# A change to a kernel

A Trainium2 kernel in Tile. Each change is traced through the code before it is run; then its result is given, and at the end why.

## The reference

~~~python
import numpy as np
def setup_inputs():
    batch, heads, seq, dim = (8, 12, 1024, 64)
    return {'Q': np.random.randn(batch, heads, seq, dim).astype(np.float32), 'K': np.random.randn(batch, heads, seq, dim).astype(np.float32), 'V': np.random.randn(batch, heads, seq, dim).astype(np.float32), 'stride': 64}
def reference(Q: np.ndarray, K: np.ndarray, V: np.ndarray, stride: int) -> np.ndarray:
    batch, heads, seq, dim = Q.shape
    scale = 1.0 / np.sqrt(dim)
    result = np.zeros_like(V)
    for i in range(seq):
        attend_positions = np.arange(0, seq, stride)
        q = Q[:, :, i:i + 1, :].copy()
        k = K[:, :, attend_positions, :].copy()
        v = V[:, :, attend_positions, :].copy()
        scores = np.einsum('bhqd,bhkd->bhqk', q, k) * scale
        weights = np.exp(scores - np.max(scores, axis=-1, keepdims=True))
        weights = weights / (np.sum(weights, axis=-1, keepdims=True) + 1e-10)
        result[:, :, i, :] = np.einsum('bhqk,bhkd->bhqd', weights, v)[:, :, 0, :]
    return result.astype(np.float32)
import numpy as _np_drawn
_drawn = setup_inputs
def setup_inputs():
    _np_drawn.random.seed(228257001)
    return _drawn()
~~~

## The kernel

This version passes the check below.

~~~python
import dataclasses
import math
from contextlib import ExitStack
import concourse.bass as bass
import concourse.tile as tile
from concourse import bass_utils, mybir
from concourse._compat import with_exitstack
FP32 = mybir.dt.float32
BF16 = mybir.dt.bfloat16
I16 = mybir.dt.int16
I32 = mybir.dt.int32
AF = mybir.ActivationFunctionType
ALU = mybir.AluOpType
def _ap_with(ap: bass.AP, new_ap, extra_offset: int = 0) -> bass.AP:
    return dataclasses.replace(
        ap, ap=[list(p) for p in new_ap], offset=ap.offset + extra_offset
    )
def _copy(nc, out: bass.AP, in_: bass.AP):
    sides = [
        mybir.BassSymbolicTensorAccessPattern(
            ap=side.ap, dtype=side.dtype, bass_ap=side,
            is_dma=True, for_custom_bir_dma=True,
        )
        for side in (in_, out)
    ]
    return nc.sync.add_instruction(
        mybir.InstDMACopy(
            name=nc.get_next_instruction_name(), engine=mybir.EngineType.SP,
            ins=sides[:1], outs=sides[1:], queue="qSPDynamicHW",
            mode="Copy",
        )
    )
class Program:
    ENGINES = ("PE", "DVE", "ACT", "POOL", "SP")
    def __init__(self, nc, tc):
        self.nc, self.tc, self.ops = nc, tc, []
        self.writer, self.readers = {}, {}
        self.leads = []
    def lead(self, engine, fn):
        self.leads.append((engine, fn))
    def op(self, engine, fn, reads=(), writes=(), after=(), lane=None, gate=None, gates=(), times=1, looped=False, last=False):
        i = len(self.ops)
        deps, own = set(after), set()
        for k in reads:
            deps.add(self.writer.get(k))
            own.add(self.writer.get(k))
        for k in writes:
            deps.update(self.readers.get(k, ()))
            deps.add(self.writer.get(k))
            own.add(self.writer.get(k))
        deps.discard(None)
        for k in reads:
            self.readers.setdefault(k, []).append(i)
        for k in writes:
            self.writer[k], self.readers[k] = i, []
        self.ops.append(dict(
            engine=engine, fn=fn, lane=lane or engine, deps=deps, own=own,
            gate=gate, gates=gates, times=times, last=last, looped=looped,
        ))
        return i
    def plan(self):
        known = {e: {} for e in self.ENGINES}
        before = {e: {} for e in self.ENGINES}
        signals = set()
        carriers = {}
        for i, o in enumerate(self.ops):
            if o["gate"]:
                carriers.setdefault(o["gate"], []).extend([i] * o["times"])
        def learn(e, d):
            for k, v in self.ops[d]["done"].items():
                known[e][k] = max(known[e].get(k, -1), v)
        for i, o in enumerate(self.ops):
            e, waits, gate_waits = o["engine"], [], list(o["gates"])
            for gate, n in o["gates"]:
                assert carriers[gate][n - 1] < i, (i, gate, n)
                learn(e, carriers[gate][n - 1])
            for d in sorted(o["deps"], reverse=True):
                p = self.ops[d]
                if p["lane"] == e and (e == "PE" or d not in o["own"]):
                    continue
                if known[e].get(p["lane"], -1) >= d:
                    continue
                assert not o["looped"], ("needs more gates", i, e, d, p["lane"])
                while d is not None and self.ops[d]["gate"]:
                    later = (j for j in range(d + 1, i) if self.ops[j]["lane"] == p["lane"])
                    d = next(later, None)
                if d is None:
                    raise AssertionError(("nothing behind the gate", i, e, p["gate"]))
                else:
                    waits.append(d)
                learn(e, d)
            o["waits"], o["gates"] = waits, gate_waits
            signals.update(waits)
            done = dict(known[e])
            if o["lane"] == e:
                for k, v in before[e].items():
                    done[k] = max(done.get(k, -1), v)
                before[e] = done
            done[o["lane"]] = i
            o["done"] = done
        counts = {}
        for i, o in enumerate(self.ops):
            transfer = o["lane"] != o["engine"]
            o["step"] = 16 if transfer else int(i in signals or o["engine"] == "PE" or o["last"])
            if o["gate"]:
                assert not transfer and i not in signals, (i, o)
                o["step"] = 0
            assert o["step"] or o["gate"] or not o["looped"], (i, o)
            if o["step"]:
                counts[o["lane"]] = counts.get(o["lane"], 0) + o["step"]
            o["count"] = counts.get(o["lane"], 0)
        return counts, list(carriers)
    def emit(self, loop):
        nc = self.nc
        engines = {
            "PE": nc.tensor, "DVE": nc.vector, "ACT": nc.scalar,
            "POOL": nc.gpsimd, "SP": nc.sync,
        }
        counts, names = self.plan()
        sems = {lane: nc.alloc_semaphore(f"at_{lane}") for lane in counts}
        gates = {name: nc.alloc_semaphore(f"gate_{name}") for name in names}
        leads = [fn() for _, fn in self.leads]
        with self.tc.tile_critical(sync_engine=mybir.EngineType.DVE, no_gpsimd_drain=True) as section:
            for e in ("ACT", "DVE", "POOL"):
                engines[e].addr_align(128, max_nops=0)
            begun = False
            for o in self.ops:
                if o["looped"]:
                    if not begun:
                        loop(sems, gates)
                        begun = True
                    continue
                for gate, n in o["gates"]:
                    assert o["engine"] == "PE" and not begun
                    engines[o["engine"]].wait_ge(gates[gate], n)
                for d in o["waits"]:
                    p = self.ops[d]
                    engines[o["engine"]].wait_ge(sems[p["lane"]], p["count"])
                r = o["fn"]()
                if o["gate"]:
                    r.then_inc(gates[o["gate"]], o["times"])
                elif o["step"]:
                    r.then_inc(sems[o["lane"]], o["step"])
            nc.sync.wait_ge(sems["ACT"], counts["ACT"])
        for r in leads:
            self.tc.declare_no_dep(section, r.ins, reason="ScalarE's next step is behind them")
        stores = [(sems[lane], n) for lane, n in counts.items() if lane.startswith("out")]
        return stores, [*sems.values(), *gates.values()]
@with_exitstack
def kernel_body(
    ctx: ExitStack,
    tc: tile.TileContext,
    Q: bass.AP,
    K: bass.AP,
    V: bass.AP,
    stride: int,
    out: bass.AP,
):
    nc = tc.nc
    B, H, S, D = Q.shape
    NK = S // stride
    scale = 1.0 / math.sqrt(D)
    P = 128
    HG = 4
    NG = B * H // HG
    NC = NG // 2
    SD = S * D
    TURN = 2
    assert B * H == NG * HG and S == 1024 and D == 64 and NK == 16 and NG % TURN == 0
    BUFS = 18
    RUNS = {0: 2, 2: 4, 6: 4, 10: 4, 14: 4, 18: 2, 20: 2, 22: 1}
    ENDS = {g + n - 1: (g, n) for g, n in RUNS.items()}
    sb = ctx.enter_context(tc.tile_pool(name="sb", bufs=1))
    ps = ctx.enter_context(tc.tile_pool(name="ps", bufs=1, space=bass.MemoryType.PSUM))
    edge = sb.tile([P, 32], FP32, name="edge")
    q_all = sb.tile([P, BUFS, 32 * D], FP32, name="q_all")
    qn = [q_all[:, i] for i in range(BUFS)]
    k_raw = sb.tile([P, NC, D], FP32, name="k_raw")
    k_bf, k_r = [sb.tile([P, NC, D], BF16, name=f"k_half{i}") for i in range(2)]
    v_raw = sb.tile([P, NC, D], FP32, name="v_raw")
    qb = [sb.tile([P, 32 * D], BF16, name=f"qb{i}") for i in range(2)]
    qt = [sb.tile([P, 32 * D], BF16, name=f"qt{i}") for i in range(2)]
    identity = sb.tile([P, P], BF16, name="identity")
    sel = sb.tile([P, 2], FP32, name="sel")
    k_t = sb.tile([P, NG + 2, 2, 4 * NK], BF16, name="k_t")
    v_all = sb.tile([P, NG + 3, 4, D], BF16, name="v_all")
    top = [sb.tile([P, 32], FP32, name=f"top{i}") for i in range(2)]
    low = sb.tile([P, 32, NK], FP32, name="low")
    ex = [sb.tile([P, 32, NK], FP32, name=f"ex{i}") for i in range(2)]
    total = [sb.tile([P, 32], FP32, name=f"total{i}") for i in range(2)]
    rec = [sb.tile([P, 32], FP32, name=f"rec{i}") for i in range(2)]
    wt_all = sb.tile([P, 2, 32, NK], BF16, name="wt_all")
    wt = [wt_all[:, i] for i in range(2)]
    wb_all = sb.tile([P, 2, 8, P], BF16, name="wb_all")
    wb = [wb_all[:, i] for i in range(2)]
    sc_ps = [ps.tile([P, 512], FP32, name=f"sc{i}") for i in range(2)]
    tp_ps = [ps.tile([P, 8, D], BF16, name=f"tp{i}") for i in range(2)]
    o_ps = ps.tile([P, 4, 512], FP32, name="o")
    prog = Program(nc, tc)
    op = prog.op
    def load(g):
        n = 32
        op("SP", lambda: _copy(
            nc, qn[g % BUFS],
            _ap_with(Q, [[HG * SD // n, n], [1, HG * SD // n]], g * HG * SD),
        ), writes=[f"qn{g % BUFS}{h}" for h in range(2)], lane=f"q{g % BUFS}")
    kv_src = [[stride * D, P], [2 * HG * SD, NC], [1, D]]
    def load_rows(name, tile_, src, lane):
        op("SP", lambda: nc.sync.dma_start(tile_, _ap_with(src, kv_src)),
           writes=[name], lane=lane)
    FIRST = NC - 1
    prog.lead("SP", lambda: nc.sync.dma_start(k_raw, _ap_with(K, kv_src)))
    prog.lead("ACT", lambda: nc.scalar.copy(k_bf[:, 0:FIRST], k_raw[:, 0:FIRST]))
    load(0)
    load_rows("v_raw", v_raw, V, "v")
    for g in range(1, BUFS):
        load(g)
    op("POOL", lambda: nc.gpsimd.memset(identity, 0.0), writes=["identity"])
    op("POOL", lambda: nc.gpsimd.affine_select(
        out=identity, in_=identity, compare_op=ALU.not_equal, fill=1.0, base=0,
        pattern=[[-1, P]], channel_multiplier=1,
    ), reads=["identity"], writes=["identity"])
    op("DVE", lambda: nc.vector.memset(k_t, 0.0),
       writes=[f"k_t{c}{s}" for c in range(2) for s in range(4)])
    op("DVE", lambda: nc.vector.memset(wt_all, 0.0), writes=["wt0", "wt1"])
    op("DVE", lambda: nc.vector.memset(wb_all, 0.0),
       writes=[f"wb{i}{a}" for i in range(2) for a in range(2)])
    op("DVE", lambda: nc.vector.tensor_reduce(
        out=sel, in_=identity.rearrange("p (q h k) -> p h q k", h=2, k=NK),
        op=ALU.max, axis=mybir.AxisListType.XY,
    ), reads=["identity"], writes=["sel"])
    op("POOL", lambda: nc.gpsimd.memset(v_all.rearrange("p g s d -> p (g s d)").bitcast(FP32), 0.0),
       writes=[f"v{c}{a}{b}{m}" for c in range(2) for a in range(2) for b in range(2) for m in range(2)] + ["none"])
    def key_rows():
        op("ACT", lambda: nc.scalar.copy(k_bf[:, FIRST:], k_raw[:, FIRST:]), writes=["k_bf"])
        op("DVE", lambda: nc.vector.transpose(
            k_r.rearrange("p n d -> p (n d)").bitcast(I32),
            k_bf.rearrange("p n d -> p (n d)").bitcast(I32),
        ), reads=["k_bf"], writes=["k_r"])
    def keys(c, h, engine):
        src, dst = 32 * (2 * c + h // 2), 32 * h
        col = NK * h
        fn = {"DVE": nc.vector.tensor_copy, "ACT": nc.scalar.copy}[engine]
        op(engine, lambda: fn(
            k_t[dst : dst + 32, c : NG : 2, :, col : col + NK],
            k_r[src : src + 32].rearrange(
                "p n (a k f) -> p a n f k", a=2, f=2
            )[:, h % 2],
        ), reads=["k_r"], writes=[f"k_t{c}{h}"])
    parts = (slice(0, 2), slice(2, NC))
    apart = []
    def values(c, a, b, m, engine="POOL"):
        src, dst, part = 32 * (2 * c + b), 32 * (2 * a + b), parts[m]
        fn = {"POOL": nc.gpsimd.tensor_copy, "ACT": nc.scalar.copy}[engine]
        op(engine, lambda: fn(
            v_all[dst : dst + 32, 3 + c + 2 * part.start : 3 + c + 2 * part.stop - 1 : 2, 2 * a + b],
            v_raw[src : src + 32, part],
        ), reads=["v_raw"] + apart * (engine == "POOL"), writes=[f"v{c}{a}{b}{m}"])
        if engine == "POOL":
            apart[:] = [f"v{c}{a}{b}{m}"]
    half = 16 * D
    def cast(g, shared):
        q, b = qn[g % BUFS], qb[g % 2]
        if shared:
            op("ACT", lambda: nc.scalar.copy(b[:, half:], q[:, half:]),
               reads=[f"qn{g % BUFS}1"], writes=[f"qb{g % 2}1"])
            op("POOL", lambda: nc.gpsimd.tensor_copy(out=b[:, 0:half], in_=q[:, 0:half]),
               reads=[f"qn{g % BUFS}0"] + apart, writes=[f"qb{g % 2}0"])
            apart[:] = [f"qb{g % 2}0"]
        else:
            op("POOL", lambda: nc.gpsimd.tensor_copy(out=b, in_=q),
               reads=[f"qn{g % BUFS}{h}" for h in range(2)] + apart,
               writes=[f"qb{g % 2}{h}" for h in range(2)])
            apart[:] = [f"qb{g % 2}0"]
    def transpose(g):
        k_in = {0: "0", 1: "1"}.get(g)
        words = qt[g % 2].bitcast(I32)
        if g >= NG:
            op("DVE", lambda: nc.vector.memset(edge[:, g - NG : g - NG + 1], 0.0), gate="turned")
            return
        op("DVE", lambda: nc.vector.transpose(
            _ap_with(words, [words.ap[0], [1, 2], [D, 16], [2, 32]]), qb[g % 2].bitcast(I32),
        ), reads=[f"qb{g % 2}0", f"qb{g % 2}1"] + [f"k_t{k_in}{h}" for h in range(4) if k_in],
           writes=[f"qt{g % 2}"], gate="turned")
    def score_products(g, k):
        for i in range(8):
            for f in range(2):
                r = nc.tensor.matmul(
                    sc_ps[g % 2][:, 64 * i : 64 * i + 64],
                    lhsT=_ap_with(qt[g % 2], [qt[g % 2].ap[0], [2, P]], extra_offset=2 * P * i + f),
                    rhs=k_t[:, k, f], start=f == 0, stop=f == 1,
                )
        return r
    def scores(g):
        op("PE", None, reads=[f"qt{g % 2}"] + [f"k_t{g % 2}{h}" for h in range(4)],
           writes=[f"sc{g % 2}"], gates=[("turned", g + 1)], looped=True)
    def largest(g):
        s = sc_ps[g % 2].rearrange("p (t k) -> p t k", k=NK)
        m = top[g % 2]
        op("DVE", lambda: nc.vector.tensor_reduce(
            out=m, in_=s, op=ALU.max, axis=mybir.AxisListType.X,
        ), reads=[f"sc{g % 2}"], writes=[f"top{g % 2}"])
        op("DVE", lambda: nc.vector.tensor_tensor(
            out=low, in0=s, in1=m.unsqueeze(2).to_broadcast([P, 32, NK]), op=ALU.subtract,
        ), reads=[f"sc{g % 2}", f"top{g % 2}"], writes=["low"])
    def raise_(g):
        op("ACT", lambda: nc.scalar.activation(
            out=ex[g % 2], in_=low, func=AF.Exp, bias=0.0, scale=scale,
        ), reads=["low"], writes=[f"ex{g % 2}"])
    def sums(g):
        op("DVE", lambda: nc.vector.tensor_reduce(
            out=total[g % 2], in_=ex[g % 2], op=ALU.add, axis=mybir.AxisListType.X,
        ), reads=[f"ex{g % 2}"], writes=[f"total{g % 2}"])
        op("DVE", lambda: nc.vector.reciprocal(rec[g % 2], total[g % 2]),
           reads=[f"total{g % 2}"], writes=[f"rec{g % 2}"])
    def weights(g):
        op("POOL", lambda: nc.gpsimd.tensor_tensor(
            out=wt[g % 2], in0=ex[g % 2],
            in1=rec[g % 2].unsqueeze(2).to_broadcast([P, 32, NK]), op=ALU.mult,
        ), reads=[f"ex{g % 2}", f"rec{g % 2}"] + [k for k in apart if k[0] == "v"], writes=[f"wt{g % 2}"], gate="weighted")
    def turn_products(g):
        for c in range(4):
            r = nc.tensor.transpose(
                tp_ps[g % 2][:, 2 * c : 2 * c + 2].rearrange("p a b -> p (a b)"),
                wt[g % 2][:, 8 * c : 8 * c + 8].rearrange("p t k -> p (t k)"), identity,
            )
        return r
    def turn(g):
        op("PE", None, reads=[f"wt{g % 2}", "identity"], writes=[f"tp{g % 2}"],
           gates=[("weighted", g + 1)] if g >= 0 else [], looped=True)
    def spread(g):
        for a in range(2):
            op("ACT", lambda a=a: nc.scalar.activation(
                out=wb[g % 2][:, :, 64 * a : 64 * a + 64], in_=tp_ps[g % 2],
                func=AF.Copy, scale=sel[:, a : a + 1],
            ), reads=[f"tp{g % 2}", "sel"], writes=[f"wb{g % 2}{a}"], gate="free" if a and not g else None)
    def output_products(g, k):
        for c in range(4):
            for u in range(2):
                r = nc.tensor.matmul(
                    _ap_with(
                        o_ps, [o_ps.ap[0], [128, 2], [256, 2], [1, D]],
                        extra_offset=512 * c + D * u,
                    ),
                    lhsT=wb[g % 2][:, 2 * c + u],
                    rhs=v_all[:, k].rearrange("p s d -> p (s d)"), start=True, stop=True,
                )
        return r
    def outputs(g):
        last = g == NG - 1
        op("PE", (lambda: output_products(g, g + 3)) if last else None, reads=[f"wb{g % 2}0", f"wb{g % 2}1"] + [
               f"v{g % 2}{a}{b}{int(g >= 4)}" if 0 <= g < NG else "none" for a in range(2) for b in range(2)
           ], writes=["o"], gates=[("free", g + 1)] if g >= 0 and not last else [], looped=not last)
    def evict(g):
        to = qn[g % BUFS].rearrange("p (b c x d) -> p c b (x d)", b=2, c=4, d=D)
        op("ACT", lambda: nc.scalar.copy(
            to, o_ps.rearrange("p c (b x) -> p c b x", b=2)
        ), reads=["o"], writes=[f"qn{g % BUFS}{n}" for n in range(2)], gate="free" if g < NG - 2 else None,
           last=g == NG - 1)
    def send(g, n):
        return _copy(
            nc,
            _ap_with(out, [[16 * D, P], [2 * SD, 2 * n], [1, 16 * D]], g * HG * SD),
            _ap_with(qn[g % BUFS], [q_all.ap[0], [1, 1], [1, 32 * n * D]]),
        )
    def store(g, n):
        op("SP", lambda: send(g, n), lane=f"out{g % BUFS}",
           reads=[f"qn{i % BUFS}{h}" for i in range(g, g + n) for h in range(2)])
    def idle(i):
        scores(i)
        turn(i - 2)
        outputs(i - 3)
    key_rows()
    for h in range(4):
        keys(0, h, "DVE")
    cast(0, True)
    transpose(0)
    for h in range(4):
        keys(1, h, "ACT")
    for c in range(2):
        for a in range(2):
            for b in range(2):
                values(c, a, b, 0)
    cast(1, True)
    idle(0)
    largest(0)
    raise_(0)
    transpose(1)
    idle(1)
    cast(2, True)
    sums(0)
    weights(0)
    early = dict(
        cast=(0, 1, 2), transpose=(0, 1), scores=(0, 1), largest=(0,), raise_=(0,), sums=(0,),
        weights=(0,),
    )
    small, large = [[(c, a, b, m) for c in range(2) for a in range(2) for b in range(2)] for m in range(2)]
    VALUES = {0: [(*q, "ACT") for q in large[:2]], 1: [(*q, "ACT") for q in large[2:4]]}
    VALUES.update((i + 2, [large[4 + i]]) for i in range(4))
    turns = (NG + 2) // TURN
    late = list(range(BUFS, NG))
    def queue(g):
        if g not in ENDS:
            return
        first, n = ENDS[g]
        store(first, n)
        while late and late[0] - BUFS <= g:
            load(late.pop(0))
    def at(i, stage, lag):
        g = i - lag
        if g in early.get(stage, ()):
            return
        if stage == "transpose" and 0 <= g < NG + 2:
            transpose(g)
        elif stage == "scores" and 0 <= g < NG + 2:
            scores(g)
        elif stage == "weights" and 0 <= g < NG:
            weights(g)
        elif stage == "turn" and 0 <= g < NG:
            turn(g)
        elif stage == "out" and -1 <= g < NG:
            outputs(g)
        elif stage == "spread" and 0 <= g < NG:
            spread(g)
        elif stage == "evict" and 0 <= g < NG:
            evict(g)
        elif stage == "cast" and 0 <= g < NG:
            cast(g, False)
        elif stage == "values" and g in VALUES:
            for q in VALUES[g]:
                values(*q)
        elif 0 <= g < NG and stage in stages:
            stages[stage](g)
    stages = dict(sums=sums, largest=largest, raise_=raise_, queue=queue)
    ORDER = "transpose0 cast-1 turn3 spread3 sums2 values2 weights2 out4 largest1 evict4 scores0 raise_1 queue5".split()
    for i in range(1, NG + 5):
        for step in ORDER:
            name = step.rstrip("-0123456789")
            at(i, name, int(step[len(name):]))
    def pe_stream(sems, gates):
        pe = nc.tensor
        done = sems["PE"]
        pe.sem_inc(gates["weighted"], 2)
        pe.sem_inc(gates["free"], 3)
        with pe.Fori(0, turns) as turn_:
            for j in range(TURN):
                i = turn_ * TURN + j
                pe.wait_ge(gates["turned"], j + 1)
                score_products(j, i).then_inc(done, 1)
                pe.wait_ge(gates["weighted"], j + 1)
                turn_products(j).then_inc(done, 1)
                pe.wait_ge(gates["free"], j + 1)
                output_products(j + 1, i).then_inc(done, 1)
            for name in ("turned", "weighted", "free"):
                pe.sem_inc(gates[name], -TURN)
    pending, sems = prog.emit(pe_stream)
    with tc.tile_critical(sync_engine=mybir.EngineType.Pool, no_gpsimd_drain=True) as landed:
        for sem, n in pending:
            nc.gpsimd.wait_ge(sem, n)
        nc.clear_and_free_semaphores(sems)
    tc.no_sync_barrier()
    end = send(NG - 1, 1)
    tc.declare_no_dep(end.ins, landed, reason="waits for the older stores alone")
_INS = ['Q', 'K', 'V', 'stride']
_OUTS = [((8, 12, 1024, 64), 'float32')]
_NUMBERS = {'stride': 64}
def kernel(**inputs):
    import numpy as _np
    import concourse.bacc as _bacc
    import concourse.tile as _tile
    from concourse import mybir as _mybir
    from concourse.bass_utils import run_bass_kernel_spmd as _run
    nc = _bacc.Bacc("TRN2", target_bir_lowering=False, num_devices=1)
    arrays, args = {}, []
    for name in _INS:
        if name in _NUMBERS:
            args.append(_NUMBERS[name])
            continue
        a = _np.ascontiguousarray(inputs[name])
        if a.dtype.kind in "iu":
            a = a.astype(_np.int64)
        arrays[f"in_{name}_dram"] = a
        args.append(nc.dram_tensor(f"in_{name}_dram", a.shape, _mybir.dt.from_np(a.dtype), kind="ExternalInput").ap())
    for i, (shape, dtype) in enumerate(_OUTS):
        dt = _mybir.dt.from_np(_np.dtype(dtype))
        args.append(nc.dram_tensor(f"out_{i}_dram", shape, dt, kind="ExternalOutput").ap())
    with _tile.TileContext(nc) as tc:
        kernel_body(tc, *args)
    r = _run(nc, [arrays], core_ids=[0])
    got = tuple(r.results[0][f"out_{i}_dram"] for i in range(len(_OUTS)))
    return got[0]
~~~

## The check

Each version is built for the chip and then run in the instruction-level simulator with its race detector on. The run must end, and the outputs must be finite and agree with the reference within bounds. A version can fail by a data race, a semaphore race, a deadlock, NaN or inf, wrong values, a read of memory that it has not written, or a refusal by the build. The simulator fills memory that was never written with NaN and refuses most reads of bytes that still belong to an earlier tile. Tile gives a tile its slot at its first write; tiles of one tag take their slots in the order in which the code first writes them, while other ready work may be reordered; a deadlock over slots is found when the kernel is built.

## Change 1, to the kernel above

~~~diff
--- before.py
+++ after.py
@@ -35,9 +35,6 @@
     def __init__(self, nc, tc):
         self.nc, self.tc, self.ops = nc, tc, []
         self.writer, self.readers = {}, {}
-        self.leads = []
-    def lead(self, engine, fn):
-        self.leads.append((engine, fn))
     def op(self, engine, fn, reads=(), writes=(), after=(), lane=None, gate=None, gates=(), times=1, looped=False, last=False):
         i = len(self.ops)
         deps, own = set(after), set()
@@ -119,8 +116,7 @@
         counts, names = self.plan()
         sems = {lane: nc.alloc_semaphore(f"at_{lane}") for lane in counts}
         gates = {name: nc.alloc_semaphore(f"gate_{name}") for name in names}
-        leads = [fn() for _, fn in self.leads]
-        with self.tc.tile_critical(sync_engine=mybir.EngineType.DVE, no_gpsimd_drain=True) as section:
+        with self.tc.tile_critical(sync_engine=mybir.EngineType.SP, no_gpsimd_drain=True):
             for e in ("ACT", "DVE", "POOL"):
                 engines[e].addr_align(128, max_nops=0)
             begun = False
@@ -142,8 +138,6 @@
                 elif o["step"]:
                     r.then_inc(sems[o["lane"]], o["step"])
             nc.sync.wait_ge(sems["ACT"], counts["ACT"])
-        for r in leads:
-            self.tc.declare_no_dep(section, r.ins, reason="ScalarE's next step is behind them")
         stores = [(sems[lane], n) for lane, n in counts.items() if lane.startswith("out")]
         return stores, [*sems.values(), *gates.values()]
 @with_exitstack
@@ -208,9 +202,7 @@
     def load_rows(name, tile_, src, lane):
         op("SP", lambda: nc.sync.dma_start(tile_, _ap_with(src, kv_src)),
            writes=[name], lane=lane)
-    FIRST = NC - 1
-    prog.lead("SP", lambda: nc.sync.dma_start(k_raw, _ap_with(K, kv_src)))
-    prog.lead("ACT", lambda: nc.scalar.copy(k_bf[:, 0:FIRST], k_raw[:, 0:FIRST]))
+    load_rows("k_raw", k_raw, K, "k")
     load(0)
     load_rows("v_raw", v_raw, V, "v")
     for g in range(1, BUFS):
@@ -232,7 +224,7 @@
     op("POOL", lambda: nc.gpsimd.memset(v_all.rearrange("p g s d -> p (g s d)").bitcast(FP32), 0.0),
        writes=[f"v{c}{a}{b}{m}" for c in range(2) for a in range(2) for b in range(2) for m in range(2)] + ["none"])
     def key_rows():
-        op("ACT", lambda: nc.scalar.copy(k_bf[:, FIRST:], k_raw[:, FIRST:]), writes=["k_bf"])
+        op("ACT", lambda: nc.scalar.copy(k_bf, k_raw), reads=["k_raw"], writes=["k_bf"])
         op("DVE", lambda: nc.vector.transpose(
             k_r.rearrange("p n d -> p (n d)").bitcast(I32),
             k_bf.rearrange("p n d -> p (n d)").bitcast(I32),
~~~

### Trace

1. The hunks in order.
 - `Program.__init__` loses `self.leads` and the method `lead`.
 - `emit` loses `leads = [fn() ...]`. The section's `sync_engine` goes from `DVE` to `SP`, and the name `section` goes.
 - The loop `for r in leads: self.tc.declare_no_dep(section, ...)` goes.
 - In `kernel_body`, `FIRST` and both `prog.lead` calls go. `load_rows("k_raw", k_raw, K, "k")` becomes op 0, on a new lane `k` with a new semaphore `at_k`.
 - `key_rows` copies all of `k_raw` into `k_bf` on ACT and declares `reads=["k_raw"]`.

2. Names. The removed ones are `leads`, `lead`, `section` and `FIRST`. The printed code used `FIRST` in the second `prog.lead` and in the `key_rows` copy, both replaced. `section` was used only in the removed loop; the later `declare_no_dep(end.ins, landed, ...)` uses `landed`, still bound by the Pool section. No dangling name is left.

3. Does the K load cover `k_raw`? The destination is `k_raw`, [128, 12, 64] fp32, and the source pattern is `[[stride * D, P], [2 * HG * SD, NC], [1, D]]`. With stride 64 and D 64 the partition step is 4096, so 128 partitions span 524288 elements. The second step is 2*4*65536 = 524288, times 12 = 6291456, which equals 96*65536. Every row lands inside K and every byte of `k_raw` is written. The transfer is plain fp32 on the SP queue, with no cast or transpose, so it suits HWDGE.

4. Is the read of `k_raw` ordered after the load? In `op`, op 0 sets `self.writer["k_raw"] = 0`. The ACT copy then gets `deps = {0}`; `deps.discard(None)` removes None only, so index 0 survives. In `plan`, `p["lane"]` is `k`, `e` is `ACT`, so the same-lane skip is not taken. `known["ACT"].get("k", -1) >= 0` is -1 >= 0, false. The op has no gate, so the `while` does not move `d`, and `waits.append(0)` follows. A value of 0 is not treated as None by `if d is None`. So a wait is planned.

5. The number waited for. Op 0 has lane `k` different from engine `SP`, so `transfer` is true, `step` is 16 and `count` is 16. `emit` issues `dma_start(...).then_inc(sems["k"], 16)` and, on ACT, `wait_ge(sems["k"], 16)`. The Trainium skill's DMA page says only the full 16 means all data has landed, and that two DMAs in flight sharing a semaphore can break such a wait. Lane `k` carries one DMA only, so 16 is met by that load alone.

6. The downstream of `k_bf`. The DVE transpose declares `reads=["k_bf"]`, so it waits on `at_ACT` for the copy, which is in `signals` and so has step 1. Previously this one wait had to cover the lead copy of columns 0 to 10 as well; now a single copy writes all 12 columns, all 128 partitions, fp32 to bf16, SBUF to SBUF. The transpose reads exactly [128, 768] bf16 viewed as I32, all of it written. The operand is legal for ScalarE.

7. Do shifted indices upset the plan? The extra op moves every other index up by one, and all relations are by index order. `carriers[gate][n - 1] < i` compares shifted with shifted. The assertion `"needs more gates"` applies to looped PE ops, whose dependencies are `qt`, `k_t`, `sc`, `wt`, `identity`, `tp`, `wb`, `v`, `none` and `o`; none names `k_raw` or lane `k`. The ACT op gained one wait and `done` maps gained one entry, which can only add knowledge. First trip `scores(0)` still learns from `transpose(0)`, a middle one from its own carrier, the last likewise.

8. Could the new ACT wait close a cycle? SP issues op 0 before `load(0)` and needs nothing for it: no prior reader of `k_raw`. ACT's first instruction waits for `at_k`, DVE waits for ACT, and SP's first 18 Q loads have no waits. Later loads wait on stores' lanes and evictions, as the numbering of `late` shows, all behind op 0 in SP order. No cycle arises.

9. Semaphore count. Lanes are 18 `q`, one `v`, one `k`, four engines, and out lanes 0, 2, 6, 10, 14, 4, so 30, plus three gates: 33 against 256 per core. `at_k` is in `sems`, so it is among those cleared at the end.

10. Entry of the section under `sync_engine=SP`. Nothing touching these tiles is emitted before the section now; the leads were the only such instructions. So the removed `declare_no_dep` has no edge left to lift, and no engine can meet unfinished outside work on entry.

11. Exit of the section. How `tile_critical` joins its engines is not printed. What is printed: SP ends with `nc.sync.wait_ge(sems["ACT"], counts["ACT"])`. The final ACT op is `evict(23)`, marked `last`, so it carries the last count. It waits for the final `outputs` on PE, which PE issues after its Fori, behind the last `sem_inc(gates[name], -TURN)`. A hub on SP therefore signals after PE's loop and after every gate carrier that PE waited for, DVE's edge memsets for `turned` at NG and NG+1 and Pool's weights among them.

12. Is the clear in the second section ordered with waits? Question: can `clear_and_free_semaphores` meet SP's own wait? With SP as the hub, the section's end comes after that wait in SP's own stream, a later point than any DVE instruction. `pending` covers the older stores, each `out` lane to its final count. `at_k` reached 16 and was consumed by ACT's first instruction, far before `evict(23)`. No pending wait on any semaphore is left.

13. The closing `send(NG - 1, 1)`. It reads `qn[23 % 18]`, that is slot 5, written by `evict(23)`. It sits on SP after the wait for ACT's full count, and the exemption from `landed` drops only the older stores. Ordered.

14. Weighing. The riskiest new access is ACT's full read of `k_raw`; `reads=["k_raw"]` together with the count of 16 on a lane of its own closes it. The moved hub is the one part whose mechanism is unseen, but SP finishes last of the engines there and nothing precedes the section. The forecast is that the version builds, ends and agrees with the reference, losing only start-up time.

Verdict before the run: it passes the check (chance of passing: 90 in 100).

### Result

The version passed the check.

## Why change 1 passed

A near version read memory that it had not written, or went out of bounds:

~~~text
RuntimeError: Attempt to read data for sbuf tensor k_raw_63 (id: 8) accessed memory that's uninitialized
~~~

From that version to this one:

~~~diff
--- before.py
+++ after.py
@@ -36,7 +36,4 @@
         self.nc, self.tc, self.ops = nc, tc, []
         self.writer, self.readers = {}, {}
-        self.leads = []
-    def lead(self, engine, fn):
-        self.leads.append((engine, fn))
     def op(self, engine, fn, reads=(), writes=(), after=(), lane=None, gate=None, gates=(), times=1, looped=False, last=False):
         i = len(self.ops)
@@ -120,6 +117,5 @@
         sems = {lane: nc.alloc_semaphore(f"at_{lane}") for lane in counts}
         gates = {name: nc.alloc_semaphore(f"gate_{name}") for name in names}
-        leads = [fn() for _, fn in self.leads]
-        with self.tc.tile_critical(sync_engine=mybir.EngineType.DVE, no_gpsimd_drain=True) as section:
+        with self.tc.tile_critical(sync_engine=mybir.EngineType.SP, no_gpsimd_drain=True):
             for e in ("ACT", "DVE", "POOL"):
                 engines[e].addr_align(128, max_nops=0)
@@ -143,6 +139,4 @@
                     r.then_inc(sems[o["lane"]], o["step"])
             nc.sync.wait_ge(sems["ACT"], counts["ACT"])
-        for r in ():
-            self.tc.declare_no_dep(section, r.ins, reason="ScalarE's next step is behind them")
         stores = [(sems[lane], n) for lane, n in counts.items() if lane.startswith("out")]
         return stores, [*sems.values(), *gates.values()]
@@ -209,7 +203,4 @@
         op("SP", lambda: nc.sync.dma_start(tile_, _ap_with(src, kv_src)),
            writes=[name], lane=lane)
-    FIRST = NC - 1
-    kx = sb.tile([P, NC, D], FP32, name="kx")
-    prog.lead("SP", lambda: nc.sync.dma_start(kx, _ap_with(K, kv_src)))
     load_rows("k_raw", k_raw, K, "k")
     load(0)
@@ -234,5 +225,5 @@
        writes=[f"v{c}{a}{b}{m}" for c in range(2) for a in range(2) for b in range(2) for m in range(2)] + ["none"])
     def key_rows():
-        op("ACT", lambda: nc.scalar.copy(k_bf[:, FIRST:], k_raw[:, FIRST:]), writes=["k_bf"])
+        op("ACT", lambda: nc.scalar.copy(k_bf, k_raw), reads=["k_raw"], writes=["k_bf"])
         op("DVE", lambda: nc.vector.transpose(
             k_r.rearrange("p n d -> p (n d)").bitcast(I32),
~~~

The weak place is the ACT copy in `key_rows`, ACT's first operation on `k_raw`. The load is now an ordinary operation, `load_rows("k_raw", k_raw, K, "k")`, with `writes=["k_raw"]`. `Program` derives waits only from declared keys, `after` lists and gates, and Tile adds none inside the critical section (likely, its code is not printed). What keeps it right is `reads=["k_raw"]`. `op` turns it into a dependency on operation 0, `plan` into a wait on lane `k`, and `emit` into `wait_ge(sems["k"], 16)`. The Trainium skill's DMA page says only the full 16 means the data has landed, and lane `k` holds one transfer.

The near version kept `nc.scalar.copy(k_bf[:, FIRST:], k_raw[:, FIRST:]), writes=["k_bf"]`, without that key. It had the same load on lane `k`, but its lead loaded `kx`, so nothing made ACT wait for `k_raw`. The simulator stopped with "uninitialized" on `k_raw_63`. That copy is the only instruction reading `k_raw`, so the message fits it alone. It also left `k_bf[:, 0:FIRST]` unwritten for the DVE transpose, a second fault the stop did not reach. The declared key closes the first fault, and the full copy `k_bf, k_raw` the second.

The rule comes from the code: between a transfer and the engine that reads it, `plan` makes a wait only where a key, an `after` entry or a gate is declared.

On a chip. No chip run of this version is shown, and a pass in the simulator leaves that open.

The trace in hindsight. The forecast was right. Steps 4 and 5 decided it: the declared key gives a dependency on index 0, and the wait is for 16 on a lane with one transfer. Step 6 closes the second risk, all 12 columns written. Recounted and agreeing: 128 × 4096 = 524288, × 12 = 6291456; 18 + 1 + 1 + 4 + 6 = 30 lanes, and 33 with three gates; slot 23 − 18 = 5. Steps 10 to 12 rest partly on the unprinted `tile_critical`, as step 11 says; the pass settles, for the simulator, the doubt over SP as `sync_engine` and over the clear. "losing only start-up time" in step 14 is not run.

To carry over. When a preloaded tile becomes an operation in a hand-built dependency planner, check that its first reader declares the key the load writes, and that the copy now covers the columns the removed early copy used to write.
